# A change to a kernel

A Trainium2 kernel in raw Bass. Each change is traced through the code before it is run; then its result is given, and at the end why.

## The inputs

From the reference program:

~~~python
D_MODEL = 1024
BATCH = 1
SEQ = 128
DEPTH = 1
DEC_BATCH = 1
DEC_SEQ = 512
PAST_LEN = 128
GRID_W = 64
N_HEADS_M = 8
HEAD_DIM_M = 128
D_MLSTM = N_HEADS_M * HEAD_DIM_M
CHUNK = 64
POOL_WINDOWS = (2, 4, 8, 16)
N_POOL_GROUPS = 4
POOL_GROUP_DIM = 128
D_POOL = N_POOL_GROUPS * POOL_GROUP_DIM
N_EXPERT_GROUPS = 4
EXPERTS_PER_GROUP = 4
N_EXPERTS = N_EXPERT_GROUPS * EXPERTS_PER_GROUP
D_EXPERT = 512
TOP_K_IN_GROUP = 2
IN_SPLITS = (D_MLSTM, D_MLSTM, D_MLSTM, D_MLSTM, 4 * N_HEADS_M, D_POOL, D_MODEL, D_MODEL)
D_IN = 4 * D_MLSTM + 4 * N_HEADS_M + D_POOL + 2 * D_MODEL
GATE_OFFSET = 4 * D_MLSTM
EPS = 1e-6
NEG = -1e30
kernel_name = "hybrid_mlstm_pool_hiermoe_diffusion_step"
~~~

The reference program's inputs, by name, type and shape:

~~~text
x_prompt: float32 [1, 128, 1024]
x_sample: float32 [1, 512, 1024]
state_C: float32 [1, 1, 2, 8, 128, 128]
state_n: float32 [1, 1, 2, 8, 128]
state_m: float32 [1, 1, 2, 8]
c: float32 [1, 1024]
c_ctx: float32 [1024]
w_mod: float32 [1, 1024, 6144]
b_mod: float32 [1, 6144]
g_norm1: float32 [1, 1024]
w_in: float32 [1, 1024, 6688]
b_in: float32 [1, 6688]
gn_gain: float32 [1, 1024]
w_pool_grp: float32 [1, 4, 128, 128]
pool_scale: float32 [1, 512]
w_proj_a: float32 [1, 1024, 1024]
w_proj_b: float32 [1, 512, 1024]
w_out: float32 [1, 1024, 1024]
g_norm2: float32 [1, 1024]
w_router_grp: float32 [1, 1024, 4]
b_router_grp: float32 [1, 4]
w_router_exp: float32 [1, 1024, 4, 4]
b_router_exp: float32 [1, 4, 4]
w_exp_gate: float32 [1, 16, 1024, 512]
w_exp_up: float32 [1, 16, 1024, 512]
w_exp_down: float32 [1, 16, 512, 1024]
g_final: float32 [1024]
~~~

## The kernel

This version passes the check below. Parts that the changes do not touch are left out, as marked.

~~~python
import concourse.bass as bass
from concourse import mybir
from contextlib import ExitStack
import numpy as np
F32 = mybir.dt.float32
F32R = mybir.dt.float32r
I32 = mybir.dt.int32
ALU = mybir.AluOpType
ACT = mybir.ActivationFunctionType
AX = mybir.AxisListType.X
P = 128
D = 1024
KT = D // P
TC, TL = 128, 512
T = TC + TL
NT = T // P
NL = TL // P
HALF = T // 2
H = 8
DH = 128
V1 = DH + 1
R16 = 2 * H
GP = 48
WIN = (2, 4, 8, 16)
NG = len(WIN)
GW, GR = 64, TL // 64
PAD = 8
CH = 2048
NRAW = 4
EG, EE = 4, 4
# ... lines 31 to 36 stand in the diff
ECH = 12
ERAW, ESPL = 4, 3
EPS = 1e-6
NEG = -1e30
SCALE = DH ** -0.5
N_MOD1 = 8
N_QK, N_V, N_U = 8, 4, 2
N_MOD2 = 16
N_O, N_G, N_B, N_A, N_OUT = 4, 8, 2, 4, 4
N_DENSE = N_MOD1 + N_QK + N_V + N_U + N_MOD2 + N_O + N_G + N_B + N_A + N_OUT
AT_QK = N_MOD1
AT_V = AT_QK + N_QK
# ... lines 49 to 55 left out
C_ID, C_ONE, C_FWD, C_BWD, C_STRICT, C_IOTA, C_NEGF, C_NEGB = (P * i for i in range(8))
# ... lines 57 to 62 left out
B_IN, B_MOD, G_1, G_2, G_F, G_N, P_S, W_END = 0, 52, 100, 108, 116, 124, 132, 136
class Steps:
    def __init__(self, eng, sem):
        self.eng, self.sem, self.base, self.n = eng, sem, 0, 0
    def on(self, ins):
        ins.then_inc(self.sem, 1)
        self.n += 1
    def wait(self):
        self.eng.wait_ge(self.sem, self.base + self.n)
    def do(self, ins):
        self.on(ins)
# ... lines 74 to 76 left out
def layer_kernel(nc, x_d, c_d, wst_d, wg_d, bg_d, col_d, wpool_d, wr_d, br_d, st_d, m0_d, cst_d,
                 rcnt_d, wexp_d, y_d, so_d, mo_d):
    ctx = ExitStack()
    with ctx:
# ... lines 81 to 84 left out
        def sem(name):
            return ctx.enter_context(nc.semaphore(name))
        cst = at("cst", 0, [P, C_END])
        ident, ones = cst[:, C_ID:C_ID + P], cst[:, C_ONE:C_ONE + P]
        iota = cst[:, C_IOTA:C_IOTA + P]
        eps = cst[:, C_EPS:C_EPS + 1]
        col = at("col", 4.25, [P, W_END])
        mod = at("mod", 4.875, [P, 48, 2])
        gain = at("gain", 5.25, [P, KT, 2])
# ... lines 94 to 115 left out
        hn = at("hn", 112, [P, KT, T])
        xT = at("xT", 132, [P, KT, T])
        rstd = at("rstd", 172.5, [P, T])
# ... lines 119 to 134 left out
        S = at("S", 51, [P, 20 * P])
# ... lines 136 to 150 left out
        CP = [at(f"CP{i}", TMP + 22.5 + 0.625 * i, [P, TC + 2 * PAD]) for i in range(2)]
# ... lines 152 to 156 left out
        xres = at("xres", 132, [P, KT, T])
        n2 = at("n2", 152, [P, KT, T])
        h2 = at("h2", 112, [P, KT, T])
        rs2 = at("rs2", 192.5, [P, T])
# ... lines 161 to 171 left out
        yh = at("yh", 96, [P, 2, D], F32R)
        yl = at("yl", 104, [P, 2, D], F32R)
        tkh = at("tkh", 152, [P, NT, D], F32R)
        tkl = at("tkl", 172, [P, NT, D], F32R)
# ... lines 176 to 184 left out
        t4 = at("t4", RT + 1.5, [P, NT, EE])
        t5 = at("t5", RT + 1.625, [P, NT, EE])
        t16 = at("t16", RT + 1.75, [P, NT, EG, EE])
        am = at("am", RT + 2.25, [P, NT + 1, NE])
        thr = at("thr", RT + 2.625, [P, 8])
        cum = at("cum", RT + 2.65625, [P, NT + 1, NE])
        lgT = at("lgT", 52, [EG + NE, T])
        yout = at("yout", 152, [P, KT, T])
        ps = ctx.enter_context(nc.psum_tensor("ps", [P, 8, 512], F32))
        def pair(e):
            return ps[:, 2 * (e % 4):2 * (e % 4) + 2, 0:HALF]
        def halves(ap):
            return ap.rearrange("p (a n) -> p a n", a=2)
        def f32(t):
            return t.bitcast(F32)
        d_const, d_x, d_st, d_pool, d_wp, d_xr = (sem(n) for n in (
            "d_const", "d_x", "d_st", "d_pool", "d_wp", "d_xr"))
        raw_full = [sem(f"raw_full{s}") for s in range(NRAW)]
        raw_free = [sem(f"raw_free{s}") for s in range(NRAW)]
        hi_ready = sem("hi_ready")
        blk_ready, blk_free = sem("blk_ready"), sem("blk_free")
        s_csil, s_sq, s_ssq, s_rstd, s_hn, s_hhi, s_hlo = (sem(n) for n in (
            "s_csil", "s_sq", "s_ssq", "s_rstd", "s_hn", "s_hhi", "s_hlo"))
        s_wgh, s_wgl, s_gps, s_gate, s_lsg, s_grow, s_gtok = (sem(n) for n in (
            "s_wgh", "s_wgl", "s_gps", "s_gate", "s_lsg", "s_grow", "s_gtok"))
        s_init, s_mrow, s_modT = sem("s_init"), sem("s_mrow"), sem("s_modT")
        s_pick, s_qst, s_kst, s_m, s_kw, s_sc, s_sev, s_tdg, s_exp, s_p, s_pv, s_nm = (
            sem(n) for n in ("s_pick", "s_qst", "s_kst", "s_m", "s_kw", "s_sc", "s_sev", "s_tdg",
                             "s_exp", "s_p", "s_pv", "s_nm"))
        m_free, qc5_free, qc1_free, pv6_free, pv7_free = (sem(n) for n in (
            "m_free", "qc5_free", "qc1_free", "pv6_free", "pv7_free"))
        s_o, s_hd, s_yh, s_yl = (sem(n) for n in ("s_o", "s_hd", "s_yh", "s_yl"))
        s_pool, s_ybh, s_mg, s_mgh, s_mgl, s_xr = (sem(n) for n in (
            "s_pool", "s_ybh", "s_mg", "s_mgh", "s_mgl", "s_xr"))
        s_sq2, s_ssq2, s_rs2, s_h2, s_lg, s_ex, s_am, s_rk, s_tkp, s_tk, s_tkl, s_cnt = (sem(n) for n in (
            "s_sq2", "s_ssq2", "s_rs2", "s_h2", "s_lg", "s_ex", "s_am", "s_rk", "s_tkp", "s_tk",
            "s_tkl", "s_cnt"))
        e_full = [sem(f"e_full{s}") for s in range(ERAW)]
        e_free = [sem(f"e_free{s}") for s in range(ERAW)]
        e_hi, e_mm = sem("e_hi"), sem("e_mm")
        e_th, e_act, e_sel, e_selp, e_selT, e_cmb, e_add, e_gat, e_aTp = (sem(n) for n in (
            "e_th", "e_act", "e_sel", "e_selp", "e_selT", "e_cmb", "e_add", "e_gat", "e_aTp"))
        e_xgh, e_xgl, e_aTh, e_aTl, e_yh, e_yl = (sem(n) for n in (
            "e_xgh", "e_xgl", "e_aTh", "e_aTl", "e_yh", "e_yl"))
        s_round = sem("s_round")
# ... lines 230 to 236 stand in the diff
        E_V, E_G8, E_U, E_O, E_Y, E_TH, E_PL, E_B, E_A, E_OUT, E_END = (
            16, 32, 33, 37, 45, 53, 69, 73, 81, 89, 97)
        CV, CU, CO, CTH, CB, CA, COUT = 8, 12, 14, 18, 26, 28, 32
        OFF_F, OFF_B = (0, 3 * P, 5 * P), (0, P, 3 * P)
        N_SMALL = 8
        HEAD_STEPS, PAIR_STEPS = 4, 18
        @block.sync
        def _(sp):
            smalls = [(cst[:, :], cst_d), (cin[:, :, :], c_d), (col[:, :], col_d),
                      (wgr[:, :, :], wg_d), (bg[:, :], bg_d), (m0[:, :], m0_d),
                      (wr[:, :, :], wr_d), (br[:, :], br_d)]
            assert len(smalls) == N_SMALL
            for dst, src in smalls:
                sp.dma_start(dst, src).then_inc(d_const, 16)
            for s in range(NRAW):
                sp.sem_inc(raw_free[s], 1)
            for s in range(ERAW):
                sp.sem_inc(e_free[s], 1)
# ... lines 255 to 265 stand in the diff
            for s in range(ERAW):
                if s == ERAW - 1:
                    sp.wait_ge(blk_ready, E_END)
                sp.dma_start(eraw[s][:, :], wexp_d[0, s, :, :]).then_inc(e_full[s], 16)
            sp.wait_ge(s_cnt, 1)
            rounds = sp.value_load(rounds_i[0:1, 0:1], min_val=1, max_val=ROUNDS)
            with sp.Fori(0, rounds) as r:
                with sp.Fori(0, NPAIR) as q:
                    n = r * NPAIR + q
                    for c in range(ERAW, ECH + ERAW):
# ... lines 276 to 283 stand in the diff
        @block.gpsimd
        def _(gp):
# ... lines 286 to 294 stand in the diff
                    gp.tensor_tensor(sq[:, 0, :], sq[:, 0, :], sq[:, k, :], ALU.add)\
                      .then_inc(done[1], 1)
            sum_squares(hn, (s_sq, s_sum1))
            gp.wait_ge(s_gtok, 1)
            gp.dma_start(stC[:, :, :, :], st_d).then_inc(d_st, 16)
            gp.wait_ge(blk_ready, E_O)
            def pick_rows(h):
                for d in range(2):
                    row = cst[0:R16, bass.ds(h + (C_ID + d * H), 1)]
                    gp.tensor_tensor(pick[d][:, :], ones[0:R16, :], row.broadcast_to([R16, P]),
                                     ALU.mult).then_inc(s_pick, 1)
            pick_rows(0)
            with gp.Fori(1, H) as h:
# ... lines 308 to 310 left out
            gp.dma_start(so_d, stC[:, :, :, :]).then_inc(s_sto, 16)
            gp.dma_start(mo_d, mlast[:, 2:3]).then_inc(s_sto, 16)
            gp.wait_ge(s_sto, 32)
            gp.dma_start(rcnt[:, :, :], rcnt_d).then_inc(d_pool, 16)
            gp.wait_ge(s_nm, H)
            gp.wait_ge(d_pool, 16)
            for g, w in enumerate(WIN):
                st.on(gp.memset(XP[0][:, :, :], 0.0))
                st.on(gp.memset(RP[0][:, :, :], 0.0))
                st.do(gp.memset(CP[0][:, :], 0.0))
                st.do(gp.tensor_copy(XP[0][:, :, PAD:PAD + GW],
                                     U[:, g, TC:T].rearrange("p (r c) -> p r c", c=GW)))
# ... lines 323 to 346 left out
                st.do(gp.tensor_tensor(mean_l, res, rcnt[:, g, TC:T].rearrange(
                    "p (r c) -> p r c", c=GW), ALU.mult))
                ul = U[:, g, TC:T].rearrange("p (r c) -> p r c", c=GW)
                st.do(gp.tensor_tensor(ul, mean_l, ul, ALU.subtract))
                st.do(gp.tensor_copy(CP[0][:, PAD:PAD + TC], U[:, g, 0:TC]))
                n, s, src = TC + 2 * PAD, 1, 0
# ... lines 353 to 357 left out
                cs = CP[src][:, PAD - w // 2:PAD - w // 2 + TC]
                st.do(gp.tensor_tensor(CP[1 - src][:, 0:TC], cs, rcnt[:, g, 0:TC], ALU.mult))
                st.do(gp.tensor_tensor(U[:, g, 0:TC], CP[1 - src][:, 0:TC], U[:, g, 0:TC],
                                       ALU.subtract))
            gp.dma_start(wpool[:, :, :], wpool_d).then_inc(d_wp, 16)
            gp.sem_inc(s_pool, 1)
            gp.wait_ge(s_mgl, KT)
            gp.dma_start(xres[:, :, :], x_d).then_inc(d_xr, 16)
            sum_squares(n2, (s_sq2, s_sum))
            gp.wait_ge(s_rs2, 1)
            for x in range(2):
# ... lines 369 to 375 stand in the diff
            st = Steps(act, a_steps)
# ... lines 377 to 401 stand in the diff
                           bias=bg[0:R16, :]).then_inc(s_gate, 1)
            act.activation(halves(gF[:, :]), ps[32:32 + R16, 6:8, 0:HALF], ACT.Identity,
                           bias=bg[32:32 + R16, :]).then_inc(s_gate, 1)
            act.wait_ge(s_lsg, 1)
            st.do(act.activation(gC[:, :], gC[:, :], ACT.Exp, scale=-1.0))
            act.activation(gC[:, :], gC[:, :], ACT.Ln, bias=cst[0:R16, C_ONE:C_ONE + 1])\
               .then_inc(s_gate, 1)
            with act.Fori(0, N_QK // NRAW) as i:
                for j in range(NRAW):
                    split_hi((j + 1) % NRAW, i + AT_QK // NRAW + (j + 1) // NRAW, (j + 1) % 2)
                    for b in range(2):
                        e = 2 * j + b
                        act.wait_ge(blk_ready, i * 8 + e + 1)
                        act.activation(halves(QK[:, i * 8 + e, :]), pair(e), ACT.Identity,
                                       bias=col[:, bass.ds(i * 8 + e + B_IN, 1)])\
                           .then_inc(blk_free, 1)
            def v_rows(v, e):
                act.wait_ge(blk_ready, e + 1)
                st.on(act.activation(Vt[:, 0:3, v, 0:DH], ps[:, 2 * (e % 4), 0:3 * P].rearrange(
# ... lines 421 to 424 left out
            for v in range(H):
                if v % 2 == 0:
                    c = AT_V + v // 2 + 1
                    split_hi(c % NRAW, c // NRAW, (v // 2 + 1) % 2)
                act.wait_ge(blk_ready, e + 1)
                act.activation(halves(vst[v % 2][:, :]), pair(e), ACT.Identity,
                               bias=col[:, 16 + v:17 + v]).then_inc(blk_free, 1)
# ... lines 432 to 439 left out
            st.on(act.activation(a_tok[:, :, :].rearrange("p t r -> p (t r)"), gps[:, 0:80], ACT.Copy))
            st.on(act.activation(wi_tok[:, 1:NT, :].rearrange("p t r -> p (t r)"), gps[:, 80:144],
                                 ACT.Exp))
            st.on(act.activation(em_tok[:, :, :].rearrange("p t r -> p (t r)"), gps[:, 144:224],
# ... lines 444 to 446 left out
            act.activation(ws_tok[:, :], ws_tok[:, :], ACT.Copy, scale=SCALE).then_inc(s_gtok, 1)
            for j in range(N_U):
                if j + 1 < N_U:
                    c = AT_U + j + 1
                    split_hi(c % NRAW, c // NRAW, (j + 1) % 2)
                for b in range(2):
                    e = E_U + 2 * j + b
                    act.wait_ge(blk_ready, e + 1)
                    act.activation(halves(U[:, 2 * j + b, :]), pair(e), ACT.Identity,
                                   bias=col[:, 24 + 2 * j + b:25 + 2 * j + b]).then_inc(blk_free, 1)
            act.wait_ge(s_gtok, 1)
            def scores_weights(i, hp, last=False):
                h, dg, off = i * 2 + hp, DG[hp], OFF[hp]
                def off_exp(d, j, o, t0, n):
                    act.activation(off[d][:, o:o + n], ps[:, 2 + d, t0:t0 + n], ACT.Exp,
                                   bias=a_tok[:, j + 1, bass.ds(h + d * H, 1)])
                def s_out(j):
# ... lines 464 to 466 left out
                    act.activation(S[:, o:o + n], ps[:, b, 0:n], ACT.Copy, scale=SCALE)\
# ... lines 468 to 480 left out
                for d in range(2):
                    act.activation(kw[hp][d][:, :], ps[:, 4, 2 * P:3 * P], ACT.Copy,
                                   scale=ws_tok[:, bass.ds(h + d * H, 1)]).then_inc(s_kw, 1)
# ... lines 484 to 500 left out
            with act.Fori(0, H // 2 - 1) as i:
# ... lines 502 to 512 left out
            split_hi(AT_O % NRAW, AT_O // NRAW, 0)
            final_state(i, 1)
            act.wait_ge(s_nm, H)
            for j in range(N_O):
                c = AT_O + j + 1
                split_hi(c % NRAW, c // NRAW, (j + 1) % 2)
                for b in range(2):
                    e, f = E_O + 2 * j + b, 2 * j + b
                    act.wait_ge(blk_ready, e + 1)
                    act.activation(halves(O[:, f, :]), pair(e), ACT.Tanh, scale=0.5,
                                   bias=col[:, 28 + f:29 + f]).then_inc(blk_free, 1)
                if j == 1:
                    act.wait_ge(s_hd, 1)
                    inv_rms(hss[:, :, :], hss[:, :, :], DH, s_o)
            act.wait_ge(blk_free, 4 + E_TH)
            with act.Fori(0, N_G // NRAW) as i:
                for j in range(NRAW):
                    c = AT_G + j + 1
                    split_hi(c % NRAW, i + c // NRAW, (j + 1) % 2)
                    for b in range(2):
                        f = 2 * j + b
                        act.wait_ge(blk_ready, i * 8 + E_TH + f + 1)
                        act.activation(halves(TH[:, i * 8 + f, :]), pair(E_TH + f), ACT.Tanh,
                                       scale=0.5, bias=col[:, bass.ds(i * 8 + 36 + f, 1)])\
                           .then_inc(blk_free, 1)
            for g in range(NG):
                act.wait_ge(blk_ready, E_PL + g + 1)
                act.activation(halves(ybh[:, g, :]), pair(E_PL + g), ACT.Copy,
                               scale=col[:, P_S + g:P_S + g + 1]).then_inc(s_ybh, 1)
            split_hi((AT_B + 1) % NRAW, (AT_B + 1) // NRAW, 1)
            for k in range(KT):
                act.activation(hhi[:, k, :], Y[:, k, :], ACT.Copy, scale=half_gn[:, k:k + 1])\
                   .then_inc(s_yh, 1)
            done = [E_B + 4, E_B + 8] + [E_A + 2 * j + 2 for j in range(6)]
            for j in range(N_A + N_OUT):
# ... lines 548 to 551 left out
                if j < 1 + N_A:
                    act.wait_ge(blk_ready, done[j])
                    split_hi(c % NRAW, c // NRAW, j % 2)
# ... lines 555 to 557 left out
                if j >= 1 + N_A:
                    act.wait_ge(blk_ready, done[j])
                    split_hi(c % NRAW, c // NRAW, j % 2)
            for k in range(KT):
                act.wait_ge(s_xr, k + 1)
                act.activation(n2[:, k, :], xres[:, k, :], ACT.Square).then_inc(s_sq2, 1)
            def expert_hi(c, n=0, used=True):
                act.wait_ge(e_full[c % ERAW], (n * (ECH // ERAW) + c // ERAW + 1) * 16)
                if used:
                    act.wait_ge(e_mm, n * ECH + c - ESPL + 1)
                act.activation(ehi[c % ESPL][:, :], eraw[c % ERAW][:, :], ACT.Copy)\
                   .then_inc(e_hi, 1)
# ... lines 570 to 580 stand in the diff
            def token_hi(t):
                act.wait_ge(s_tkp, t + 1)
                act.activation(tkh[:, t, :].rearrange("p (a n) -> p a n", a=2),
                               ps[:, 4 + 2 * (t % 2):6 + 2 * (t % 2), :], ACT.Copy)\
                   .then_inc(s_tk, 1)
            for t in range(2):
                token_hi(t)
            act.wait_ge(s_ex, 1)
            act.activation(t4[:, :, :], t4[:, :, :], ACT.Exp).then_inc(s_lg, 1)
            act.wait_ge(s_ex, 2)
            act.activation(r5[:, 4, :], r5[:, 4, :], ACT.Exp).then_inc(s_lg, 1)
            for t in range(2, NT):
# ... lines 593 to 599 left out
            def tanh_gate(x, n):
                act.wait_ge(e_mm, n * ECH + 4 * x + 4)
                act.activation(th[:, :], ps[:, 0, :], ACT.Tanh, scale=0.5).then_inc(e_th, 1)
# ... lines 603 to 606 left out
            def out_hi(x, n):
# ... lines 608 to 610 left out
                act.activation(yh[:, x, :].rearrange("p (a n) -> p a n", a=2), ps[:, 2:4, :],
                               ACT.Copy, scale=wslot[:, x:x + 1]).then_inc(e_yh, 1)
# ... lines 613 to 615 left out
            rounds = act.value_load(rounds_i[0:1, 0:1], min_val=1, max_val=ROUNDS)
            with act.Fori(0, rounds) as r:
                with act.Fori(0, NPAIR) as q:
                    n = r * NPAIR + q
# ... lines 620 to 631 left out
                    st_i.on(act.activation(flat[:, 0:1024].rearrange("p (a n) -> p a n", a=2),
                                           ps[:, 4:6, :], ACT.Copy))
                    st_i.on(act.activation(flat[:, 1024:2 * T], ps[:, 6, 0:2 * P], ACT.Copy))
# ... lines 635 to 644 left out
            for k in range(KT):
                act.wait_ge(e_add, rounds * (NPAIR * KT) + k + 1)
                act.activation(h2[:, k, :], xres[:, k, :], ACT.Square).then_inc(s_sqf, 1)
            act.wait_ge(s_ssf, 1)
            inv_rms(halves(rs2[:, :]), ps[:, 0:2, 0:HALF], D, s_rsf)
        @block.vector
        def _(dve):
# ... lines 652 to 660 left out
            dve.sem_inc(qc1_free, 1)
            dve.sem_inc(pv6_free, 1)
            dve.sem_inc(pv7_free, 1)
            dve.memset(csil[:, :, 0:2], 0.0).then_inc(s_csil, 1)
            dve.memset(csil[:, :, 4:6], 0.0).then_inc(s_csil, 1)
            dve.wait_ge(d_const, 16 * N_SMALL)
            dve.wait_ge(s_csil, 3)
            sl = csil[:, :, 2:4]
            st.do(dve.scalar_tensor_tensor(sl, sl, 1.0, cin[:, :, :], ALU.add, ALU.mult))
            dve.tensor_scalar(sl, sl, 0.5, None, ALU.mult).then_inc(s_csil, 1)
            st.on(dve.tensor_scalar(col[:, 28:52], col[:, 28:52], 0.5, None, ALU.mult))
            st.on(dve.tensor_scalar(half_gn[:, :], col[:, G_N:G_N + KT], 0.5, None, ALU.mult))
# ... lines 673 to 681 stand in the diff
                                    by(col[:, B_MOD:B_MOD + 16].unsqueeze(2), [P, 16, 2]), ALU.add))
# ... lines 683 to 703 stand in the diff
               .then_inc(s_lsg, 1)
            dve.wait_ge(s_gate, 3)
            st.wait()
            st.do(dve.tensor_tensor(gF[:, :], gB[:, :], gC[:, :], ALU.subtract))
            with dve.Fori(0, N_QK // NRAW) as i:
                for j in range(NRAW):
                    split_lo((j + 1) % NRAW, (j + 1) % 2, i * 4 + j + 1)
            split_lo((AT_V + 1) % NRAW, 1, CV + 1)
            mf, mb = cst[0:R16, C_MF:C_MF + 1], cst[0:R16, C_MB:C_MB + 1]
            segs = ((0, TC), (TC, T))
            def scans(dst_f, dst_b, src, initial, op):
                for (a, b), ini in zip(segs, initial):
                    st.on(dve.tensor_tensor_scan(dst_f[:, a:b], gOne[:, a:b], src[:, a:b], ini,
                                                 ALU.mult, op))
                    rev = slice(b - 1, a - 1 if a else None, -1)
                    st.on(dve.tensor_tensor_scan(dst_b[:, rev], gOne[:, rev], src[:, rev], ini,
                                                 ALU.mult, op))
                st.wait()
            def pick(dst, f, b):
                st.do(dve.tensor_scalar(f, f, mf, None, ALU.mult))
                st.do(dve.scalar_tensor_tensor(dst, b, mb, f, ALU.mult, ALU.add))
# ... lines 725 to 731 left out
            st.on(dve.tensor_scalar(negM[:, :], gB[:, :], -1.0, None, ALU.mult))
            st.on(dve.scalar_tensor_tensor(gC[:, :], gF[:, :], -1.0, gB[:, :], ALU.mult, ALU.subtract))
            for c, src in ((0, gB), (1, gF)):
                st.on(dve.tensor_scalar(mlast[:, 3:4], src[:, TC - 1:TC], mf, None, ALU.mult))
# ... lines 736 to 738 left out
            st.on(dve.tensor_tensor(mlast[:, 2:3], mlast[:, 0:1], mlast[:, 1:2], ALU.add))
            st.on(dve.tensor_scalar(gI[:, TC:T], negM[:, TC:T], m0[:, :], None, ALU.add))
            dve.tensor_scalar(gF[:, 0:TC], gA[:, 0:TC], mlast[:, 0:1], None, ALU.subtract)\
# ... lines 742 to 745 left out
            def exponents(i, hp):
                h = i * 2 + hp
                dve.wait_ge(s_m, h + 1)
                for d in range(2):
                    neg = cst[:, (C_NEGF, C_NEGB)[d]:(C_NEGF, C_NEGB)[d] + P]
                    for t in range(NT):
                        src = ps[:, 4, d * P:(d + 1) * P] if t == 0 else \
                            ps[:, 2 + d, (t - 1) * P:t * P]
                        ins = dve.scalar_tensor_tensor(
                            DG[hp][d][:, t, :], src, a_tok[:, t, bass.ds(h + d * H, 1)], neg,
                            ALU.add, ALU.min)
                    ins.then_inc(s_tdg, 1)
            def products(i, hp):
                h, dg, off = i * 2 + hp, DG[hp], OFF[hp]
                dve.wait_ge(s_sev, h * 5 + 5)
                for d in range(2):
# ... lines 762 to 765 left out
                    ins = dve.tensor_tensor(diag, diag, S[:, :].rearrange(
                        "p (j x) -> p j x", x=TL + P)[:, 0:NL, 0:P], ALU.mult)
                    if d == 1:
                        ins.then_inc(m_free, 1)
                    dve.tensor_tensor(dg[d][:, 0, :], dg[d][:, 0, :], S[:, 2048:2048 + P], ALU.mult)
                    for j in (range(0, 3), range(1, 4))[d]:
                        o = (OFF_F, OFF_B)[d][j - d]
                        t0, n = ((j + 1) * P, (3 - j) * P) if d == 0 else (0, j * P)
                        ins = dve.tensor_tensor(off[d][:, o:o + n], off[d][:, o:o + n],
                                                S[:, j * TL + t0:j * TL + t0 + n], ALU.mult)
                ins.then_inc(s_p, 1)
            def numerators(i, hp):
                h = i * 2 + hp
                dve.wait_ge(s_modT, h + 2)
                dve.tensor_tensor(mod[:, bass.ds(h * 4 + 16, 4), :],
                                  ps[:, 5, 0:8].rearrange("p (j c) -> p j c", c=2),
                                  by(col[:, bass.ds(h * 4 + B_MOD + 16, 4)].unsqueeze(2),
# ... lines 783 to 797 left out
            def outputs(i, hp, last=False):
# ... lines 799 to 815 left out
                if not last:
                    dve.tensor_copy(qst[:, :], QK[:, h + 1, TC:T]).then_inc(s_qst, 1)
                assert hs.n == HEAD_STEPS, hs.n
            dve.tensor_copy(qst[:, :], QK[:, 0, TC:T]).then_inc(s_qst, 1)
            exponents(0, 0)
            products(0, 0)
            with dve.Fori(0, H // 2 - 1) as i:
# ... lines 823 to 841 left out
            for t in range(NT):
                hv = Vt[:, t, :, 0:DH]
                st.do(dve.tensor_tensor(tmp, hv, hv, ALU.mult))
                ins = dve.tensor_reduce(hss[:, t, :], tmp, AX, ALU.add)
                if t < NT - 1:
                    st.do(ins)
                else:
                    ins.then_inc(s_hd, 1)
# ... lines 850 to 857 left out
            for k in range(KT):
# ... lines 859 to 861 left out
                st.on(dve.scalar_tensor_tensor(Y[:, k, 0:3 * P], O[:, k, 0:3 * P], 1.0,
# ... lines 863 to 866 left out
            with dve.Fori(0, N_G // NRAW) as i:
                for j in range(NRAW):
                    split_lo((AT_G + j + 1) % NRAW, (j + 1) % 2, i * 4 + CTH + j + 1)
            for g in range(NG):
                dve.wait_ge(s_ybh, g + 1)
                dve.scalar_tensor_tensor(halves(ybl[:, g, :]), pair(E_PL + g),
                                         col[:, P_S + g:P_S + g + 1], halves(f32(ybh[:, g, :])),
                                         ALU.mult, ALU.subtract).then_inc(blk_free, 1)
            split_lo((AT_B + 1) % NRAW, 1, CB + 1)
            for k in range(KT):
# ... lines 877 to 881 left out
                dve.scalar_tensor_tensor(halves(TH[:, k, :]), halves(TH[:, k, :]), 1.0, pair(e),
# ... lines 883 to 885 left out
            dve.tensor_scalar(half_gate[:, :, :], mod[:, 16:24, :], 0.5, None, ALU.mult)\
               .then_inc(v_steps, 1)
            st.n += 1
            for k in range(KT):
# ... lines 890 to 892 left out
                dve.scalar_tensor_tensor(halves(TH[:, KT + k, :]), halves(TH[:, KT + k, :]), 1.0,
# ... lines 894 to 907 left out
            dve.wait_ge(d_xr, 16)
            st.wait()
            for k in range(KT):
# ... lines 911 to 913 left out
                for j, (c, src, a, b) in enumerate(((0, pa[:, 0:TC], 0, TC),
                                                    (1, pa[:, TC:HALF], TC, HALF),
                                                    (1, pb[:, 0:HALF], HALF, T))):
                    st.on(dve.scalar_tensor_tensor(xres[:, k, a:b], src, half_gate[:, k, c:c + 1],
                                                   xres[:, k, a:b], ALU.mult, ALU.add))
# ... lines 919 to 929 left out
            st.do(dve.scalar_tensor_tensor(gain[:, :, :], mod[:, 32:40, :], 1.0,
                                           by(col[:, G_2:G_2 + KT].unsqueeze(2), [P, KT, 2]),
                                           ALU.add, ALU.mult))
            st.on(dve.memset(am[:, NT, :], 0.0))
            st.on(dve.memset(cum[:, 0, :], 0.0))
            dve.wait_ge(s_rs2, 1)
            for k in range(KT):
                dve.tensor_tensor(h2[:, k, :], xres[:, k, :], rs2[:, :], ALU.mult).then_inc(s_hn2, 1)
# ... lines 938 to 980 left out
            st.on(dve.tensor_tensor(t5[:, :, :], o1[:, :, :], o2[:, :, :], ALU.add))
# ... lines 982 to 996 left out
            st.on(dve.tensor_tensor(o1[:, :, :], o1[:, :, :], over(wa, EE), ALU.mult))
# ... lines 998 to 1024 left out
            def add_out(k, count, steps):
                dve.wait_ge(e_cmb, count)
                b = 2 + 2 * (k % 3)
                for c, src, a0, b0 in ((0, ps[:, b, 0:TC], 0, TC), (1, ps[:, b, TC:HALF], TC, HALF)):
                    steps.on(dve.scalar_tensor_tensor(xres[:, k, a0:b0], src,
                                                      mod[:, 40 + k, c:c + 1],
                                                      xres[:, k, a0:b0], ALU.mult, ALU.add))
                dve.scalar_tensor_tensor(xres[:, k, HALF:T], ps[:, b + 1, 0:HALF],
                                         mod[:, 40 + k, 1:2], xres[:, k, HALF:T],
                                         ALU.mult, ALU.add).then_inc(e_add, 1)
# ... lines 1035 to 1054 left out
            rounds = dve.value_load(rounds_i[0:1, 0:1], min_val=1, max_val=ROUNDS)
            with dve.Fori(0, rounds) as r:
                with dve.Fori(0, NPAIR) as q:
                    n = r * NPAIR + q
# ... lines 1059 to 1075 left out
                    out_lo(0, n)
                    act_lo(1, n)
                    expert_lo(12, n)
                    for a in range(2):
                        tokens_lo(a, n * 2 + 3 + a)
                    expert_lo(13, n)
                    expert_lo(14, n)
                    out_lo(1, n)
                    assert it.n == PAIR_STEPS, it.n
                dve.tensor_scalar(rank[:, :, :], rank[:, :, :], -float(SLOTS), None, ALU.add)\
                   .then_inc(s_round, 1)
# ... lines 1087 to 1096 stand in the diff
                return nc.tensor.matmul(out, lhsT, rhs, start=start, stop=stop)
            def three(groups, lh, ll, rh, rl, start, stop):
                for l, r, a, b in ((lh, rh, start, False), (lh, rl, False, False),
                                   (ll, rh, False, stop)):
                    for out, cut in groups:
                        last = mm(out, l, cut(r), a, b)
                return last
            def cut_half(a):
                return lambda r: r[:, a * HALF:(a + 1) * HALF]
            def block_out(e, wh, wl, kt, at_w, rh, rl, ready=None):
                groups = [(pair(e)[:, a, :], cut_half(a)) for a in range(2)]
                for k in range(kt):
# ... lines 1109 to 1122 left out
            def mod_chunk(slot, use, out, c2):
                pe.wait_ge(raw_full[slot], (use + 1) * 16)
                for k in range(KT):
                    last = mm(out, csil[:, k, 2 - 2 * c2:6 - 2 * c2],
                              raw[slot][:, k * 2 * P:(k + 1) * 2 * P],
                              k == 0 and c2 == 0, k == KT - 1 and c2 == 1)
                last.then_inc(raw_free[slot], 1)
            def square_sums(sq, summed, done):
                pe.wait_ge(summed, KT - 1)
                for a in range(2):
                    last = mm(ps[:, a, 0:HALF], ones, sq[:, 0, a * HALF:(a + 1) * HALF], True, True)
                last.then_inc(done, 1)
            pe.wait_ge(d_const, 16 * N_SMALL)
            pe.wait_ge(s_csil, 4)
            for c in range(N_MOD1):
# ... lines 1138 to 1145 stand in the diff
                                           ident[0:4, 0:4])
            last.then_inc(s_modT, 1)
            pe.wait_ge(s_wgl, 1)
            for k in range(KT):
                pe.wait_ge(s_hlo, k + 1)
                last = three([(ps[0:GP, 6 + a, 0:HALF], cut_half(a)) for a in range(2)],
                             wgh[:, k, :], wgl[:, k, :], hhi[:, k, :], hlo[:, k, :],
                             k == 0, k == KT - 1)
            last.then_inc(s_gps, 1)
            pe.wait_ge(s_gate, 2)
            with pe.Fori(0, N_QK // NRAW) as i:
                for j in range(NRAW):
                    dense(AT_QK + j, j % 2, 2 * j, i, per_i=8)
# ... lines 1159 to 1191 left out
            pe.wait_ge(d_st, 16)
            pe.wait_ge(s_init, 2)
            def scores(i, hp):
                h = i * 2 + hp
                first = isinstance(h, int) and h == 0
                pe.wait_ge(s_pick, h * 2 + 2)
                pe.wait_ge(m_free, h + 1)
                for d in range(2):
                    mm(ps[:, 2 + d, :], pick[d][:, :], negM[:, TC:T], True, True)
                for d in range(2):
                    mm(ps[:, 4, d * P:(d + 1) * P], pick[d][:, :], negM[:, 0:TC], True, True)
                pe.wait_ge(s_kst, h + 1)
                nc.tensor.transpose(ps[:, 4, 2 * P:3 * P], kst[:, 0:P], ident).then_inc(s_m, 1)
                if not first:
                    pe.wait_ge(s_mrow, h + 2)
                    pe.wait_ge(s_sev, h * 5)
                mm(ps[:, 0, 0:P], kst[:, 0:P], QK[:, h, 0:P], True, True).then_inc(s_sc, 1)
                if not first:
                    pe.wait_ge(qc1_free, h * 2 - 1)
                for j in range(NL):
                    if j:
                        pe.wait_ge(s_sev, h * 5 + j)
                    mm(ps[:, (j + 1) % 2, :], kst[:, (j + 1) * P:(j + 2) * P], QK[:, h, TC:T],
                       True, True).then_inc(s_sc, 1)
            def values(i, hp, last=False):
                h = i * 2 + hp
                def pv(t, bank, free):
                    pe.wait_ge(*free)
                    for d in range(2):
                        tiles = [t] if t == 0 else (range(1, t + 1), range(t, NT))[d]
                        for s in tiles:
# ... lines 1223 to 1230 left out
                            ins = mm(ps[:, bank, d * V1:(d + 1) * V1], w, Vt[:, s, h, :],
                                     s == tiles[0], s == tiles[-1])
                    ins.then_inc(s_pv, 1)
                pe.wait_ge(s_mrow, h + 3)
                pe.wait_ge(qc5_free, h * 3 + 1)
                for b in range(2):
                    ins = mm(ps[:, 5, 4 * b:4 * b + 4], mrow[:, b * P:(b + 1) * P], ident[0:4, 0:4],
                             True, True)
                ins.then_inc(s_modT, 1)
# ... lines 1240 to 1244 left out
                for t in range(NL):
# ... lines 1246 to 1249 left out
                    mm(ps[:, (5, 1)[t % 2], 0:2 * V1].rearrange("p (d n) -> p d n", n=V1),
# ... lines 1251 to 1256 left out
                for d in range(2):
                    ins = mm(ps[:, 7, d * V1:(d + 1) * V1], kw[hp][d][:, :], Vt[:, 0, h, :],
                             True, True)
                ins.then_inc(s_pv, 1)
# ... lines 1261 to 1267 left out
            with pe.Fori(0, H // 2 - 1) as i:
# ... lines 1269 to 1293 left out
            with pe.Fori(0, N_G // NRAW) as i:
# ... lines 1295 to 1297 left out
            pe.wait_ge(d_wp, 16)
            for g in range(NG):
                e = E_PL + g
                pe.wait_ge(blk_free, e + 1)
                for a in range(2):
                    last = mm(pair(e)[:, a, :], wpool[:, g, :], U[:, g, a * HALF:(a + 1) * HALF],
# ... lines 1304 to 1315 left out
            square_sums(n2, s_sum, s_ssq2)
            for k in range(KT):
                pe.wait_ge(s_h2, k + 1)
                for a in range(2):
                    last = mm(ps[0:EG + NE, 2 + a, 0:HALF], wr[:, k, :],
                              h2[:, k, a * HALF:(a + 1) * HALF], k == 0, k == KT - 1)
            last.then_inc(s_lgp, 1)
            def token_major(t):
                if t >= 2:
                    pe.wait_ge(s_tkl, t - 1)
                for k in range(KT):
                    last = nc.tensor.transpose(ps[:, 4 + 2 * (t % 2) + k // 4, (k % 4) * P:
                                                  (k % 4 + 1) * P], h2[:, k, t * P:(t + 1) * P], ident)
# ... lines 1329 to 1341 left out
            mm(out, cst[:, C_STRICT:C_STRICT + P], am[:, :, :], True, False)
            mm(out, ones, cum[:, :, :], False, True).then_inc(s_rk, 1)
            for t in range(4, NT):
                token_major(t)
            def gather():
                for k in range(KT):
                    out = ps[:, 4 + k // 2, (k % 2) * 2 * SLOTS:(k % 2 + 1) * 2 * SLOTS]
                    for t in range(NT):
                        for src in (tkh, tkl):
                            last = mm(out, src[:, t, k * P:(k + 1) * P], sel[:, t, :],
# ... lines 1352 to 1354 left out
            def combine(adds, k):
                if k >= 3:
                    pe.wait_ge(e_add, adds + k - 2)
                b = 2 + 2 * (k % 3)
                parts = [(x, src) for x in range(2) for src in (yh, yl)]
                for x, src in parts:
                    for a in range(2):
                        last = mm(ps[:, b + a, 0:HALF], src[:, x, k * P:(k + 1) * P],
                                  selT[:, x, a * HALF:(a + 1) * HALF],
# ... lines 1364 to 1405 left out
            rounds = pe.value_load(rounds_i[0:1, 0:1], min_val=1, max_val=ROUNDS)
            with pe.Fori(0, rounds) as r:
                with pe.Fori(0, NPAIR) as q:
                    n = r * NPAIR + q
# ... lines 1410 to 1418 left out
                    pe.wait_ge(e_add, n * KT + KT)
                    for x in range(2):
# ... lines 1421 to 1424 left out
                        for t in range(NT):
                            last = mm(ps[:, 7, x:x + 1], f32(sel[:, t, x * SLOTS:(x + 1) * SLOTS]),
                                      wtok[:, t, bass.ds(q * 2 + x, 1)], t == 0, t == NT - 1)
                    last.then_inc(e_selp, 1)
                    down(0, n)
                    inner_T(1, n)
                    pe.wait_ge(e_sel, n + 2)
                    pe.wait_ge(e_selT, n + 2)
                    gather()
                    pe.wait_ge(e_aTl, n * 2 + 2)
                    pe.wait_ge(e_yl, n * 2 + 3)
                    down(1, n)
            pe.wait_ge(e_xgl, rounds * (NPAIR * 2) + 2)
# ... lines 1438 to 1444 stand in the diff
    c[:, C_ID:C_ID + P] = r == q
    c[:, C_ONE:C_ONE + P] = 1
    c[:, C_STRICT:C_STRICT + P] = r < q
    c[:, C_IOTA:C_IOTA + P] = q
    c[:, C_NEGF:C_NEGF + P] = np.where(r <= q, 0, NEG)
    c[:, C_NEGB:C_NEGB + P] = np.where(r >= q, 0, NEG)
    c[:H, C_MF] = 1
    c[H:R16, C_MB] = 1
    c[:, C_WT:C_WT + 4 * NT] = np.tile([8, 4, 2, 1], NT)
    c[:, C_THR:C_THR + ROUNDS] = np.arange(ROUNDS) * SLOTS
    c[:, C_EPS] = EPS
# ... lines 1456 to 1459 left out
    for g, w in enumerate(WIN):
        cnt[g, :TC] = width(TC, w)
        cnt[g, TC:] = np.outer(width(GR, w), width(GW, w)).ravel()
    return c, np.ascontiguousarray(np.broadcast_to(1 / cnt, (P, NG, T)), dtype=np.float32)
def _layout(i):
# ... lines 1465 to 1472 left out
    g0 = 4 * D
    pool, ga, gb = g0 + 4 * H, g0 + 4 * H + NG * P, g0 + 4 * H + NG * P + D
    qkvu = np.r_[0:3 * D, pool:pool + NG * P]
    late = np.r_[3 * D:4 * D, gb:gb + D, ga:ga + D]
    wm = i["w_mod"][0].reshape(KT, P, -1, 2, 2, P).transpose(2, 4, 1, 0, 3, 5).reshape(-1, P, CH)
    wst = np.concatenate([wm[:N_MOD1], chunks(w[:, qkvu], KT), wm[N_MOD1:], chunks(w[:, late], KT),
# ... lines 1479 to 1482 left out
    for dst, src in ((0, 0), (8, 16), (32, 8), (40, 24)):
        wg[:, :, dst:dst + H] = w[:, g0 + src:g0 + src + H].reshape(KT, P, H).transpose(1, 0, 2)
        bg[dst:dst + H, 0] = b[g0 + src:g0 + src + H]
    col = np.concatenate([cols(b[qkvu]), cols(b[late]), cols(i["b_mod"][0]), cols(i["g_norm1"][0]),
                          cols(i["g_norm2"][0]), cols(i["g_final"]), cols(i["gn_gain"][0]),
                          cols(i["pool_scale"][0])], axis=1)
    wr = np.concatenate([i["w_router_grp"][0], i["w_router_exp"][0].reshape(D, NE)], 1)
    br = np.concatenate([i["b_router_grp"][0], i["b_router_exp"][0].reshape(NE)])
    st = np.concatenate([i["state_C"][0, 0], i["state_n"][0, 0][..., None]], -1)
    up = lambda a: a.reshape(NPAIR, 2, 2, 4, P, DE).transpose(0, 1, 2, 4, 3, 5).reshape(
        NPAIR, 2, 2, P, CH)
    down = i["w_exp_down"][0].reshape(NPAIR, 4, 2, P, D).transpose(0, 1, 3, 2, 4).reshape(
        NPAIR, 4, P, CH)
    gu = np.stack([up(i["w_exp_gate"][0]), up(i["w_exp_up"][0])], 2).reshape(NPAIR, 8, P, CH)
    ex = np.concatenate([gu, down], 1)
    cst, rcnt = _constants()
    return dict(
        x=fm(np.concatenate([i["x_prompt"][0], i["x_sample"][0]])),
        c=fm(np.stack([i["c_ctx"], i["c"][0]])), wst=wst, wg=wg, bg=bg, col=col,
# ... lines 1502 to 1506 left out
def kernel(**inputs):
# ... lines 1508 to 1519 left out
    y = got["out_y"].transpose(2, 1, 0).reshape(T, D)
    so = got["out_so"].transpose(1, 2, 0, 3)
    return (np.ascontiguousarray(y[:TC])[None], np.ascontiguousarray(y[TC:])[None],
# ... lines 1523 to 1525 left out
~~~

## The check

Each version is built for the chip and then run in the instruction-level simulator with its race detector on. The run must end, and the outputs must be finite and agree with the reference within bounds. A version can fail by a data race, a semaphore race, a deadlock, NaN or inf, wrong values, a read of memory that it has not written, or a refusal by the build. The simulator fills memory that was never written with NaN and refuses most reads of bytes that still belong to an earlier tile.

## Change 1, to the kernel above

~~~diff
--- before.py
+++ after.py
@@ -31,6 +31,7 @@
 NE = EG * EE
 DE = 512
 FT = DE // P
+N_YD = 5
 SLOTS = 128
 ROUNDS = -(-T // SLOTS)
 NPAIR = NE // 2
@@ -230,7 +231,8 @@
         s_hn2, s_sum, s_lgp, s_lgT, s_sumf, s_sum1 = (sem(n) for n in (
             "s_hn2", "s_sum", "s_lgp", "s_lgT", "s_sumf", "s_sum1"))
         s_sqf, s_ssf, s_rsf, s_out = sem("s_sqf"), sem("s_ssf"), sem("s_rsf"), sem("s_out")
-        s_yo, s_sto = sem("s_yo"), sem("s_sto")
+        s_yo, s_yp, s_yg, s_sto, s_modded = (sem(n) for n in (
+            "s_yo", "s_yp", "s_yg", "s_sto", "s_modded"))
         a_steps, v_steps, g_steps = sem("act_steps"), sem("dve_steps"), sem("pool_steps")
         v_head, v_item, a_head = sem("dve_head_steps"), sem("dve_item_steps"), sem("act_loop_steps")
         block = ctx.enter_context(nc.Block())
@@ -255,11 +257,10 @@
             def load_raw(i, s):
                 sp.wait_ge(raw_free[s], i + 1)
                 sp.dma_start(raw[s][:, :], wst_d[i * NRAW + s, :, :]).then_inc(raw_full[s], 16)
-            for s in range(NRAW):
-                if s == 2:
-                    sp.dma_start(xT[:, :, :], x_d).then_inc(d_x, 16)
-                load_raw(0, s)
-            with sp.Fori(1, N_DENSE // NRAW) as i:
+            for c in range(N_MOD1):
+                load_raw(c // NRAW, c % NRAW)
+                sp.dma_start(xT[:, c, :], x_d[:, c, :]).then_inc(d_x, 16)
+            with sp.Fori(N_MOD1 // NRAW, N_DENSE // NRAW) as i:
                 for s in range(NRAW):
                     load_raw(i, s)
             sp.wait_ge(blk_ready, E_OUT)
@@ -276,8 +277,13 @@
                         sp.wait_ge(e_free[c % ERAW], n * (ECH // ERAW) + c // ERAW + 1)
                         sp.dma_start(eraw[c % ERAW][:, :], wexp_d[q + c // ECH, c % ECH, :, :])\
                           .then_inc(e_full[c % ERAW], 16)
-            for k in range(KT):
-                sp.wait_ge(s_yo, k + 1)
+            first, last = list(range(N_YD)), list(range(N_YD, KT))
+            order = sorted(first + last, key=lambda k: k * 3 if k < N_YD else (k - N_YD) * 5 + 4)
+            for k in order:
+                if k < N_YD:
+                    sp.wait_ge(s_yo, k + 1)
+                else:
+                    sp.wait_ge(s_yp, k - N_YD + 1)
                 sp.dma_start(y_d[:, k, :], yout[:, k, :]).then_inc(s_out, 16)
             sp.wait_ge(s_out, 16 * KT)
             sp.wait_ge(s_sto, 32)
@@ -286,9 +292,9 @@
             st = Steps(gp, g_steps)
             gp.memset(gOne[:, :], 1.0).then_inc(s_init, 1)
             gp.memset(Vt[:, :, :, DH:V1], 1.0).then_inc(s_init, 1)
-            def sum_squares(sq, done):
+            def sum_squares(sq, done, n=KT):
                 gp.wait_ge(done[0], 1)
-                for k in range(1, KT):
+                for k in range(1, n):
                     gp.wait_ge(done[0], k + 1)
                     if k > 1:
                         gp.wait_ge(done[1], k - 1)
@@ -369,7 +375,12 @@
                 gp.memset(f32(yh[:, x, :]), 0.0).then_inc(e_yh, 1)
                 gp.memset(f32(yl[:, x, :]), 0.0).then_inc(e_yl, 1)
             gp.memset(f32(selT[:, :, :]), 0.0).then_inc(e_selT, 1)
-            sum_squares(h2, (s_sqf, s_sumf))
+            sum_squares(h2, (s_sqf, s_sumf), KT // 2)
+            gp.wait_ge(s_yg, KT)
+            gp.wait_ge(s_rsf, 1)
+            for k in range(N_YD, KT):
+                gp.tensor_tensor(yout[:, k, :], yout[:, k, :], rs2[:, :], ALU.mult)\
+                  .then_inc(s_yp, 1)
         @block.scalar
         def _(act):
             act.sem_inc(blk_free, 4)
@@ -377,25 +388,32 @@
             def split_hi(slot, use, p):
                 act.wait_ge(raw_full[slot], (use + 1) * 16)
                 act.activation(whi[p][:, :], raw[slot][:, :], ACT.Copy).then_inc(hi_ready, 1)
+            def modulate(x, k, shift, normed, done):
+                act.wait_ge(normed, k + 1)
+                for c, a, b in ((0, 0, TC), (1, TC, T)):
+                    ins = act.activation(x[:, k, a:b], x[:, k, a:b], ACT.Identity,
+                                         bias=mod[:, shift + k, c:c + 1], scale=gain[:, k, c:c + 1])
+                ins.then_inc(done, 1)
             def inv_rms(out, in_, n, sem_):
                 st.do(act.activation(out, in_, ACT.Ln, bias=eps, scale=1.0 / n))
                 act.activation(out, out, ACT.Exp, scale=-0.5).then_inc(sem_, 1)
             act.wait_ge(d_const, 16 * N_SMALL)
             act.activation(csil[:, :, 2:4], cin[:, :, :], ACT.Tanh, scale=0.5).then_inc(s_csil, 1)
             act.activation(wgh[:, :, :], wgr[:, :, :], ACT.Copy).then_inc(s_wgh, 1)
-            act.wait_ge(d_x, 16)
             for k in range(KT):
+                act.wait_ge(d_x, 16 * (k + 1))
                 act.activation(hn[:, k, :], xT[:, k, :], ACT.Square).then_inc(s_sq, 1)
-            act.wait_ge(s_ssq, 1)
-            inv_rms(halves(rstd[:, :]), ps[:, 0:2, 0:HALF], D, s_rstd)
             for b in range(2):
-                if b:
-                    split_hi(AT_QK % NRAW, AT_QK // NRAW, 0)
                 act.wait_ge(raw_free[NRAW - 1], b + 2)
                 act.activation(mrow1[:, b * 512:(b + 1) * 512], ps[0:4, 2 + b, :], ACT.Copy)\
                    .then_inc(s_mrow, 1)
+                if b == 0:
+                    split_hi(AT_QK % NRAW, AT_QK // NRAW, 0)
+            act.wait_ge(s_ssq, 1)
+            inv_rms(halves(rstd[:, :]), ps[:, 0:2, 0:HALF], D, s_rstd)
             for k in range(KT):
-                act.wait_ge(s_hn, k + 1)
+                modulate(hn, k, 0, s_hn, s_modded)
+                act.wait_ge(s_modded, k + 1)
                 act.activation(hhi[:, k, :], hn[:, k, :], ACT.Copy).then_inc(s_hhi, 1)
             act.wait_ge(s_gps, 1)
             act.activation(halves(gI[:, :]), ps[0:R16, 6:8, 0:HALF], ACT.Identity,
@@ -570,11 +588,7 @@
             act.wait_ge(s_ssq2, 1)
             inv_rms(halves(rs2[:, :]), ps[:, 0:2, 0:HALF], D, s_rs2)
             for k in range(KT):
-                act.wait_ge(s_hn2, k + 1)
-                for c, a, b in ((0, 0, TC), (1, TC, T)):
-                    ins = act.activation(h2[:, k, a:b], h2[:, k, a:b], ACT.Identity,
-                                         bias=mod[:, 24 + k, c:c + 1], scale=gain[:, k, c:c + 1])
-                ins.then_inc(s_h2, 1)
+                modulate(h2, k, 24, s_hn2, s_h2)
             act.wait_ge(s_lgp, 1)
             act.activation(halves(lgT[:, :]), ps[0:EG + NE, 2:4, 0:HALF], ACT.Copy)\
                .then_inc(s_lgT, 1)
@@ -673,9 +687,6 @@
             dve.wait_ge(s_wgh, 1)
             dve.tensor_tensor(wgl[:, :, :], wgr[:, :, :], f32(wgh[:, :, :]), ALU.subtract)\
                .then_inc(s_wgl, 1)
-            dve.wait_ge(s_rstd, 1)
-            for k in range(KT):
-                st.on(dve.tensor_tensor(hn[:, k, :], xT[:, k, :], rstd[:, :], ALU.mult))
             split_lo(AT_QK % NRAW, 0, 0)
             dve.wait_ge(s_modT, 1)
             st.do(dve.tensor_tensor(mod[:, 0:16, :], ps[:, 4, 0:32].rearrange("p (j c) -> p j c", c=2),
@@ -683,21 +694,17 @@
             st.do(dve.scalar_tensor_tensor(gain[:, :, :], mod[:, 8:16, :], 1.0,
                                            by(col[:, G_1:G_1 + KT].unsqueeze(2), [P, KT, 2]),
                                            ALU.add, ALU.mult))
-            def modulate(dst, src, k, shift):
-                return [dve.tensor_scalar(dst[:, k, a:b], src[:, k, a:b], gain[:, k, c:c + 1],
-                                          mod[:, shift + k, c:c + 1], ALU.mult, ALU.add)
-                        for c, a, b in ((0, 0, TC), (1, TC, T))]
             def input_lo(k):
                 dve.wait_ge(s_hhi, k + 1)
                 dve.tensor_tensor(hlo[:, k, :], hn[:, k, :], f32(hhi[:, k, :]), ALU.subtract)\
                    .then_inc(s_hlo, 1)
-            for k in range(KT):
-                ctx_part, lat_part = modulate(hn, hn, k, 0)
-                st.on(ctx_part)
-                lat_part.then_inc(s_hn, 1)
-                if k:
-                    input_lo(k - 1)
-            input_lo(KT - 1)
+            dve.wait_ge(s_rstd, 1)
+            for k in range(KT + 2):
+                if k < KT:
+                    dve.tensor_tensor(hn[:, k, :], xT[:, k, :], rstd[:, :], ALU.mult)\
+                       .then_inc(s_hn, 1)
+                if k >= 2:
+                    input_lo(k - 2)
             dve.wait_ge(s_gate, 2)
             st.on(dve.tensor_scalar(gB[:, :], gF[:, :], 0.0, None, ALU.min))
             dve.scalar_tensor_tensor(gC[:, :], gF[:, :], -1.0, gF[:, :], ALU.mult, ALU.max)\
@@ -1087,10 +1094,14 @@
                 dve.wait_ge(s_round, r + 1)
             for k in range(KT):
                 add_out(k, rounds * (NPAIR * KT) + k + 1, st)
+            for k in range(KT):
+                dve.tensor_scalar(yout[:, k, :], xres[:, k, :], col[:, G_F + k:G_F + k + 1], None,
+                                  ALU.mult).then_inc(s_yg, 1)
+            dve.wait_ge(s_yg, KT)
             dve.wait_ge(s_rsf, 1)
-            for k in range(KT):
-                dve.scalar_tensor_tensor(yout[:, k, :], xres[:, k, :], col[:, G_F + k:G_F + k + 1],
-                                         rs2[:, :], ALU.mult, ALU.mult).then_inc(s_yo, 1)
+            for k in range(N_YD):
+                dve.tensor_tensor(yout[:, k, :], yout[:, k, :], rs2[:, :], ALU.mult)\
+                   .then_inc(s_yo, 1)
         @block.tensor
         def _(pe):
             def mm(out, lhsT, rhs, start, stop):
@@ -1138,8 +1149,7 @@
                 q = c // 2
                 mod_chunk(c % NRAW, c // NRAW, ps[0:4, 2 + q // 2, (q % 2) * 2 * P:
                                                   (q % 2 + 1) * 2 * P], c % 2)
-                if c == N_MOD1 // 2 - 1:
-                    square_sums(hn, s_sum1, s_ssq)
+            square_sums(hn, s_sum1, s_ssq)
             for b in range(8):
                 pe.wait_ge(s_mrow, b // 4 + 1)
                 last = nc.tensor.transpose(ps[:, 4, 4 * b:4 * b + 4], mrow1[:, b * P:(b + 1) * P],
@@ -1438,7 +1448,15 @@
             outputs_split(rounds * NPAIR)
             for k in range(KT):
                 combine(rounds * (NPAIR * KT), k)
-            square_sums(h2, s_sumf, s_ssf)
+            for k in [*range(KT // 2, KT), 0]:
+                if k:
+                    pe.wait_ge(s_sqf, k + 1)
+                else:
+                    pe.wait_ge(s_sumf, KT // 2 - 1)
+                for a in range(2):
+                    last = mm(ps[:, a, 0:HALF], ones, h2[:, k, a * HALF:(a + 1) * HALF],
+                              k == KT // 2, k == 0)
+            last.then_inc(s_ssf, 1)
 def _constants():
     c = np.zeros((P, C_END), np.float32)
     r, q = np.arange(P)[:, None], np.arange(P)[None, :]
~~~

### Trace

1. The hunks in diff order.
   - `N_YD = 5` is added.
   - Semaphores `s_yp`, `s_yg`, `s_modded` are added.
   - SP start: `xT` is loaded as eight DMAs, all on `d_x`, interleaved with raw chunks 0..7. The loop now starts at 2.
   - SP tail: the `y_d` stores are reordered and wait on `s_yo` or `s_yp`.
   - Pool: `sum_squares` takes `n`. The last call sums four blocks, then Pool scales `yout[5..7]`.
   - ACT: adds `modulate`, per-block `d_x` waits, `mrow1` copies ahead of `inv_rms`, and modulation of `hn`.
   - DVE start: the `hn` multiply moves below `gain` and is interleaved with `input_lo`.
   - DVE tail: `yout = xres * g_final` comes before `s_rsf`, then a multiply by `rs2` for blocks 0..4.
   - PE: `square_sums(hn)` runs after all eight mod chunks. The final sum is five accumulated blocks in banks 0 and 1.

2. The raw loads. `load_raw(c // NRAW, c % NRAW)` for c = 0..3 waits `raw_free[s] >= 1`, which the initial `sem_inc` meets. For c = 4..7 it waits for 2, given by PE chunks 0..3. `Fori(2, ...)` continues at use 2, where slot 0 waits for 3, given by PE chunk 4. PE needs `raw_full`, `d_const` and `s_csil`, none of which depends on x. The counts close.

3. The x loads. SP issues `sp.dma_start(xT[:, c, :], x_d[:, c, :]).then_inc(d_x, 16)` for each c. ACT runs `act.wait_ge(d_x, 16 * (k + 1))` and then squares `xT[:, k, :]`. Does `d_x >= 16` mean block 0 has landed? Between x DMA 0 and x DMA 1, SP waits only on `raw_free[1] >= 1`, already met. The same holds for slots 2 and 3. So x DMAs 0, 1, 2 and 3 can all be in flight, with no wait on `d_x` among them.

4. Tracing the first value: each DMA contributes sixteen separate completion increments. If DMA 0 has given 15 and DMA 1 has given 1, `d_x` is 16 and ACT reads block 0 with one share missing. The Trainium skill's page "DMA: Bandwidth & Descriptors" states that completion is not FIFO per issuing engine. It also states that two in-flight DMAs sharing one semaphore let a `16*(k+1)` wait pass early. A middle trip, k = 3, waits for 64 and can be filled partly by DMA 4. DMA 4 is issued after `raw_free[0] >= 2`, which PE chunk 0 gives without looking at x. Only k = 7, waiting for 128, is exact. Seven waits can be met by different sets of increments, on every schedule. The old single DMA with `d_x >= 16` had no such mix, and the eight small loads on `d_const` are awaited only at their full 128.

5. ACT and PE order at the start. Does moving `inv_rms` deadlock? PE runs eight chunks, then waits `s_sum1 >= 7`, which Pool gives after eight squares. ACT squares first, then copies bank 2 at `raw_free[3] >= 2` (after chunk 3) and bank 3 at `>= 3` (after chunk 7). `split_hi` of slot 0 needs use 2, which arrives after chunk 4. PE's ones matmuls use banks 0 and 1 and its transposes use bank 4, so the copies of banks 2 and 3 meet no writer. No cycle appears.

6. The `hn` chain. DVE writes `mod` and `gain`, then increments `s_hn`. ACT waits `s_hn >= k+1`, modulates both column ranges, increments `s_modded`, waits for it and makes `hhi`. DVE at trip k = 2 writes `hn[2]` and then waits `s_hhi >= 1` for block 0; the last trip, k = 9, waits for 8. DVE's overwrite of ACT's squares and Pool's sum is ordered through `s_sum1`, `s_ssq` and `s_rstd`. The per-partition scale and bias are ordinary ACT operands. The chain closes. Whether `hhi`, `hlo` or `mrow1` overlaps `xT`, now read later, cannot be told: their lines are left out.

7. The final sum. Pool adds blocks 1..3 into 0 and gives `s_sumf` 3. PE waits `s_sqf` 5, 6, 7, 8 for blocks 4..7, then `s_sumf >= 3` for block 0. `start` is true at k = 4 and `stop` at k = 0. The two groups lie in banks 0 and 1, so neither start clears the other. Pool never writes blocks 4..7. The sum covers all eight once.

8. DVE tail. Is `xres` safe to read right after `add_out`? `add_out` ends with an increment of `e_add`, and the new `tensor_scalar` loop starts with no wait. PE's combine of k = 7 waits for `e_add` of `adds + 5`, so through `e_cmb` DVE has seen blocks 0..4 finished. For blocks 5, 6 and 7 nothing DVE waited on covers its own writes. The old code had `s_rsf` here, which follows the ACT squares and every `e_add`. The Trainium skill's Vector page says the DRAIN does not make a same-engine read-after-write safe, though one intervening op removed the measured staleness. Seven ops separate the write and read of block 7, so the value is probably right, but an order by semaphore is missing. This is a possible second finding.

9. `yout` occupies 152..172 KiB, over `tkh`. The last `gather` reading `tkh` is earlier in PE order than the combine that gives `e_cmb`, and the PE page states that matmuls complete in program order. DVE multiplies `yout[0..4]` after `s_yg >= 8` and `s_rsf`, and Pool does 5..7 after the same waits. All operands are in SBUF, legal for Pool.

10. The stores. The order is 0, 1, 5, 2, then 3 and 6 (both key 9, kept in list order), then 4, 7. Waits on `s_yo` reach 1..5 and on `s_yp` 1..3, matching eight increments. `s_out >= 128` is the full total. This closes.

11. Weighing. The shared `d_x` with partial waits is met first, holds on every schedule and lies at the start of the run. The unordered `xres` read on DVE comes at the very end and is less certain to be reported. The forecast is a semaphore race on `d_x`: ACT's wait for 16 can be met by increments of several x DMAs.

Verdict before the run: it fails with a semaphore race (chance of passing: 13 in 100).

### Result

The version failed with a semaphore race.

~~~text
SemaphoreRace: Activation (I-633) waits for semaphore $101 d_x >= 16, which can be met by SP (I-197) (incremented it to 16) and also by SP (I-206) (incremented it to 64): on hardware the wait may pass after either.
~~~

## Trying a fix

Steps 3 and 4 found it: ACT's I-633 wait for d_x >= 16 can be met by x DMA I-197 (count 16) or I-206 (count 64). Each block needs its own semaphore. Step 8's unordered xres read is mended too, by waiting on e_add per block.

~~~diff
--- before.py
+++ after.py
@@ -199,6 +199,7 @@
         def f32(t):
             return t.bitcast(F32)
-        d_const, d_x, d_st, d_pool, d_wp, d_xr = (sem(n) for n in (
-            "d_const", "d_x", "d_st", "d_pool", "d_wp", "d_xr"))
+        d_const, d_st, d_pool, d_wp, d_xr = (sem(n) for n in (
+            "d_const", "d_st", "d_pool", "d_wp", "d_xr"))
+        d_x = [sem(f"d_x{k}") for k in range(KT)]
         raw_full = [sem(f"raw_full{s}") for s in range(NRAW)]
         raw_free = [sem(f"raw_free{s}") for s in range(NRAW)]
@@ -260,5 +261,5 @@
             for c in range(N_MOD1):
                 load_raw(c // NRAW, c % NRAW)
-                sp.dma_start(xT[:, c, :], x_d[:, c, :]).then_inc(d_x, 16)
+                sp.dma_start(xT[:, c, :], x_d[:, c, :]).then_inc(d_x[c], 16)
             with sp.Fori(N_MOD1 // NRAW, N_DENSE // NRAW) as i:
                 for s in range(NRAW):
@@ -402,5 +403,5 @@
             act.activation(wgh[:, :, :], wgr[:, :, :], ACT.Copy).then_inc(s_wgh, 1)
             for k in range(KT):
-                act.wait_ge(d_x, 16 * (k + 1))
+                act.wait_ge(d_x[k], 16)
                 act.activation(hn[:, k, :], xT[:, k, :], ACT.Square).then_inc(s_sq, 1)
             for b in range(2):
@@ -1096,4 +1097,5 @@
                 add_out(k, rounds * (NPAIR * KT) + k + 1, st)
             for k in range(KT):
+                dve.wait_ge(e_add, rounds * (NPAIR * KT) + k + 1)
                 dve.tensor_scalar(yout[:, k, :], xres[:, k, :], col[:, G_F + k:G_F + k + 1], None,
                                   ALU.mult).then_inc(s_yg, 1)
~~~

Each d_x[k] receives only its own DMA's sixteen increments, so a wait for 16 is exact. N_MOD1 and KT are both 8, so every block has its load. Seven more semaphores should fit. The e_add counts are those that ACT already awaits, and DVE has issued all the additions by then, so no cycle arises. The main remaining risk is that left-out placements of hhi or hlo overlap xT blocks that are still unread. Chance of passing: 80 in 100.

The patched version passed the check.

The run confirms that the patched version passes the check; it was not run on a chip. The patch cures the fault: each wait for 16 now needs one copy's full count, and all eight loads keep their interleaving. It gives up only seven more semaphores. The `e_add` wait closes step 8's gap block by block, but no run tested that hunk alone, so its need is not proven by the check.

## Why change 1 failed

The deciding rule is in the Trainium skill's page "DMA: Bandwidth & Descriptors": a copy's engines post their increments separately, so copies in flight on one semaphore can fill each other's count. Before the change a single copy of `xT` had `d_x` to itself, and its full count was awaited.

A chip can be harmed: ACT could square stale `xT` bytes. The page reports stale reads from this pattern in one trn2 test program; this kernel was not run on a chip.

The trace in hindsight. The forecast was right. Steps 3 and 4 decided it, and they hold.

Step 8's second finding stood in the failing version: blocks 5, 6 and 7 of `xres` had no wait before they were read. The patched version covers it with `dve.wait_ge(e_add, rounds * (NPAIR * KT) + k + 1)` in front of each read. Whether the checker would have reported it alone was not run.

Step 6 left overlaps with `xT` open because lines are left out; the pass shows only that the checker found none. Step 9 also leans on partly printed PE code.

To carry over. When one DMA is split into several that share a semaphore, check whether the waits for partial counts can pass while more than one of them is in flight. Give each in-flight copy its own semaphore, wait only for the full total, or order each later copy after the partial wait or after the full count of the copies before it.
